# A change to a kernel

A Trainium2 kernel in Tile. Each change is traced through the code before it is run; then its result is given, and at the end why.

## The inputs

From the reference program:

~~~python
D_MODEL = 1024
BATCH = 1
SEQ = 1024
DEPTH = 2
PLE_DIM = 256
GRID_W = 64
N_MIXERS = 2
N_A_LAYERS = (DEPTH + 1) // 2
N_B_LAYERS = DEPTH // 2
SG_CHUNK = 128
SG_INNER = 2 * D_MODEL
SG_GROUPS = 8
NA_HEAD_DIM = 64
NA_HEADS = D_MODEL // NA_HEAD_DIM
NA_WIN_ROWS = 8
NA_WIN_COLS = 16
NA_COL_BLOCK = 16
NA_KEY_COLS = NA_COL_BLOCK + NA_WIN_COLS
FFN_HIDDEN = ((8 * D_MODEL // 3 + 127) // 128) * 128
CONV_WIDTH = 3
DEEPNORM_ALPHA = (2 * DEPTH) ** 0.25
DEEPNORM_BETA = (8 * DEPTH) ** -0.25
LN_EPS = 1e-5
NEG_INF = -1e30
kernel_name = "hybrid_gmlp_natten_convffn_deepnorm_encoder"
_first_inputs = setup_inputs
_narrow_inputs = setup_inputs
~~~

The reference program's inputs, by name, type and shape:

~~~text
x: float32 [1, 1024, 1024]
p: float32 [2, 1, 1024, 256]
sg_w_in: float32 [1, 1024, 4096]
sg_b_in: float32 [1, 4096]
sg_ln_g: float32 [1, 2048]
sg_ln_b: float32 [1, 2048]
sg_w_s: float32 [1, 8, 128, 128]
sg_b_s: float32 [1, 8, 128]
sg_w_out: float32 [1, 2048, 1024]
sg_b_out: float32 [1, 1024]
na_w_qkv: float32 [1, 1024, 3072]
na_b_qkv: float32 [1, 3072]
na_rpb: float32 [1, 16, 15, 31]
na_w_o: float32 [1, 1024, 1024]
na_b_o: float32 [1, 1024]
ln1_g: float32 [2, 1024]
ln1_b: float32 [2, 1024]
ln2_g: float32 [2, 1024]
ln2_b: float32 [2, 1024]
ffn_w_up: float32 [2, 1024, 5632]
ffn_b_up: float32 [2, 5632]
ffn_conv_w: float32 [2, 3, 5632]
ffn_conv_b: float32 [2, 5632]
ffn_w_down: float32 [2, 2816, 1024]
ffn_b_down: float32 [2, 1024]
ple_w_proj: float32 [2, 256, 1024]
ple_w_gate: float32 [2, 1024, 1024]
ple_b_gate: float32 [2, 1024]
~~~

## The kernel

This version passes the check below. Parts that the changes do not touch are left out, as marked.

~~~python
import functools
import math
from contextlib import ExitStack
import concourse.bass as bass
import concourse.tile as tile
from concourse import mybir
from concourse.masks import make_identity
F32 = mybir.dt.float32
F32R = mybir.dt.float32r
AF = mybir.ActivationFunctionType
ALU = mybir.AluOpType
PSUM = bass.MemoryType.PSUM
DRAM = bass.MemoryType.DRAM
P = 128
T = 1024
D = 1024
NT = T // P
ND = D // P
E = 2048
NE = E // P
F = 2816
NF = F // P
R = 3
ALPHA = 4.0 ** 0.25
EPS = 1e-5
BIG = 8e30
C_U = 0
C_UP = 16
C_QKV = C_UP + 2 * 220
C_GATE = C_QKV + 24
C_BO = C_GATE + 16
NCOL = C_BO + 8
(R_BV, R_SG, R_SB, R_BS, R_BOUT) = (0, 2, 4, 6, 7)
R_L = 8
class Trunk:
    def __init__(self, ctx, tc, a, out, dbg=None):
        self.tc, self.nc, self.a, self.out, self.dbg = tc, tc.nc, a, out, dbg
        pool = lambda name, **k: ctx.enter_context(tc.tile_pool(name=name, bufs=1, **k))
        self.cp = pool("cp")
        self.wp = pool("wp")
        self.big = pool("big")
        self.sp = pool("sp")
        self.dp = pool("dp", space=DRAM)
        self.pp = pool("pp", space=PSUM)
        self.n = 0
        self.pend = []
    def name(self, s):
        self.n += 1
        return f"{s}_{self.n}"
    def slot(self, s, dtype):
        return self.big.tile([P, 8, T], dtype, tag=f"big{s}", name=self.name(f"big{s}"))
    def single(self, i, dtype):
        return self.big.tile([P, T], dtype, tag=f"s{i}", name=self.name(f"s{i}"))
    def ps(self):
        return self.pp.tile([P, 2, 512], F32, tag="ps", name=self.name("ps"), bufs=4)
    def bank(self):
        return self.pp.tile([P, 512], F32, tag="ps", name=self.name("bank"), bufs=4)
    def small(self, cols=1):
        return self.sp.tile([P, 64], F32, tag="st", name=self.name("st"), bufs=6)[:, :cols]
    def tmp(self):
        return self.wp.tile([P, T], F32, tag="tmp", name=self.name("tmp"), bufs=1)
    def row(self, i, n=1):
        t = self.wp.tile([P, D], F32, tag="bc", name=self.name("bc"), bufs=3)
        self.nc.sync.dma_start(t, self.a["rows"][i : i + 1, :].broadcast_to([P, D]))
        return t
    def load(self, src):
        t = self.wp.tile([P, T], F32, tag="bc", name=self.name("bc"), bufs=3)
        self.nc.sync.dma_start(t, src)
        return t
    def split(self, hi, lo, x):
        self.nc.scalar.copy(hi, x)
        self.nc.vector.tensor_tensor(lo, x, hi.bitcast(F32), op=ALU.subtract)
    def split2(self, h, l, x):
        self.split(h, l, x)
        return h, l
    def raw(self, src, shape=(P, T)):
        n = math.prod(shape[1:])
        r = self.wp.tile([P, T], F32, tag="wr", name=self.name("wr"), bufs=2)[:, :n]
        v = r if len(shape) == 2 else r.rearrange("p (k f) -> p k f", k=shape[1])
        self.nc.sync.dma_start(v, src)
        return r
    def chunk(self, src, shape=(P, T)):
        r = self.raw(src, shape)
        n = r.shape[1]
        h = self.wp.tile([P, T], F32R, tag="wh", name=self.name("wh"), bufs=3)[:, :n]
        l = self.wp.tile([P, T], F32R, tag="wl", name=self.name("wl"), bufs=3)[:, :n]
        self.split(h, l, r)
        return h, l
    def mm3(self, out, lh, ll, rh, rl, start, stop, more=False):
        mm = functools.partial(self.nc.tensor.matmul, skip_group_check=more)
        mm(out, lh, rh, start=start, stop=False)
        mm(out, lh, rl, start=False, stop=False)
        mm(out, ll, rh, start=False, stop=stop)
    def flush(self):
        while self.pend:
            self.pend.pop(0)()
    def dump(self, key, XH, XL):
        if self.dbg and key in self.dbg:
            self.flush()
            for k in range(8):
                t = self.tmp()
                self.nc.vector.tensor_tensor(t, XH[:, k, :].bitcast(F32), XL[:, k, :].bitcast(F32), op=ALU.add)
                self.nc.sync.dma_start(self.dbg[key][k], t)
    def ws_half(self, ps, w, X, half, ks, first, last, order=None):
        h, l = w
        XH, XL = X
        sl = slice(half * 512, half * 512 + 512)
        for k in ks:
            kb = slice(k * P, k * P + P)
            rh, rl = XH[:, k, sl], XL[:, k, sl]
            out = ps[:, half, :]
            if order:
                rh, rl = order(rh), order(rl)
                out = out.rearrange("p (g r c) -> p g r c", r=8, c=16)
            self.mm3(out, h[:, kb], l[:, kb], rh, rl,
                     start=first and k == ks[0], stop=last and k == ks[-1])
    def ws_blocks(self, srcs, X, evac):
        n0 = 3
        ws = [self.chunk(srcs[j]) for j in range(n0)]
        pss = []
        for j in range(n0):
            pss.append(self.ps())
            self.ws_half(pss[j], ws[j], X, 0, range(8), True, True)
            if self.pend:
                self.pend.pop(0)()
        self.flush()
        for j in range(n0):
            self.ws_half(pss[j], ws[j], X, 1, range(8), True, True)
            evac(j, pss[j])
        for j in range(n0, len(srcs)):
            w = self.chunk(srcs[j])
            ps = self.ps()
            for half in range(2):
                self.ws_half(ps, w, X, half, range(8), True, True)
            evac(j, ps)
    def tm_part1(self, w, y, ks, acc, ring, residual, prep):
        nc = self.nc
        i = ri = 0
        for h in range(2):
            pss = [self.ps() for _ in range(4)]
            for c in range(0, len(ks), 2):
                kk = ks[c : c + 2]
                src = w[h, kk[0] : kk[-1] + 1].rearrange("k p f -> p k f")
                wh, wl = self.chunk(src, (P, len(kk), 512))
                yy = []
                for k in kk:
                    yh, yl = ring(i)
                    i += 1
                    self.split(yh, yl, y(k))
                    yy.append((yh, yl))
                if h == 0:
                    last = c + 2 >= len(ks)
                    while ri < NT and (last or ri < c):
                        residual(ri)
                        ri += 1
# ... lines 156 to 168 left out
    def tm_part2(self, ks, acc, yhl, w2, g, b, X, xb=None, cols=None):
        nc = self.nc
        ys, wts = yhl, w2
        XH, XL = X()
        stats = {}
        def product(t):
            ts = slice(t * P, t * P + P)
            ps = self.ps()
            for h in range(2):
                fs = slice(h * 512, h * 512 + 512)
                for q in range(len(ks)):
                    self.mm3(ps[:, h, :], ys[q][0][:, ts], ys[q][1][:, ts], wts[q][0][:, fs], wts[q][1][:, fs],
                             start=q == 0, stop=q == len(ks) - 1)
            a = acc[:, t, :]
            psf = ps.rearrange("p h f -> p (h f)")
            st = self.small(4)
            nc.vector.scalar_tensor_tensor(a, psf, 1.0, a, op0=ALU.mult, op1=ALU.add, accum_out=st[:, 0:1])
            nc.vector.tensor_scalar(st[:, 1:2], st[:, 0:1], -1.0 / D, None, op0=ALU.mult)
            nc.scalar.activation(psf, a, AF.Square, bias=st[:, 1:2], accum_out=st[:, 2:3])
            nc.gpsimd.tensor_scalar(st[:, 3:4], st[:, 2:3], 1.0 / D, EPS, op0=ALU.mult, op1=ALU.add)
            nc.gpsimd.tensor_tensor(st[:, 3:4], st[:, 3:4], self.mhalf, op=ALU.pow)
            nc.vector.scalar_tensor_tensor(a, a, st[:, 1:2], g, op0=ALU.add, op1=ALU.mult)
            nc.vector.scalar_tensor_tensor(a, a, st[:, 3:4], b, op0=ALU.mult, op1=ALU.add)
# ... lines 192 to 214 left out
        self.pend = [lambda t=t: turn(t) for t in (6, 7)]
        return XH, XL
    def start(self, a, xr, XH, XL):
        nc = self.nc
        r = self.wp.tile([P, T], F32, tag="wr", name="wr0", bufs=2)
        h = self.wp.tile([P, T], F32R, tag="wh", name="wh0", bufs=3)
        l = self.wp.tile([P, T], F32R, tag="wl", name="wl0", bufs=3)
# ... lines 222 to 231 left out
    def gmlp(self):
        nc, a = self.nc, self.a
        XH, XL = self.slot("A", F32R), self.slot("B", F32R)
# ... lines 235 to 238 left out
        vst = self.sp.tile([P, NT, 8], F32, tag="dst", name="vst", bufs=1)
# ... lines 240 to 270 left out
        def vview(v, t):
            return v.rearrange("p (q g) (e f) -> p q g e f", q=2, e=2)[:, :, t // 2, t % 2, :]
        sg = [self.row(R_SG), self.row(R_SB)]
        sg2 = [self.wp.tile([P, D], F32, tag="tmp", name="sg2", bufs=1)]
        nc.sync.dma_start(sg2[0], a["rows"][R_SG + 1 : R_SG + 2, :].broadcast_to([P, D]))
        sg2.append(self.row(R_SB + 1))
        def norm_v(t):
# ... lines 278 to 286 left out
            for v, (g, b) in ((v1, sg), (v2, sg2)):
                vv = vview(v, t)
                nc.vector.scalar_tensor_tensor(vv, vv, st[:, 4:5], g.rearrange("p (q f) -> p q f", q=2), op0=ALU.add, op1=ALU.mult)
                nc.vector.scalar_tensor_tensor(vv, vv, st[:, 7:8], b.rearrange("p (q f) -> p q f", q=2), op0=ALU.mult, op1=ALU.add)
        bs = None
        ws = None
        y = []
        def ublock(j):
            w = self.chunk(a["w_u"][j])
            ps = self.ps()
            for half in range(2):
                self.ws_half(ps, w, (XH, XL), half, range(8), True, True)
            if j < 6:
                dst = self.single(j, F32)
            elif j < 14:
                dst = v1[:, j - 6, :]
            else:
                dst = v2[:, j - 14, :]
            nc.scalar.activation(dst, ps.rearrange("p h f -> p (h f)"), AF.Gelu, bias=self.cols[:, C_U + j : C_U + j + 1])
            y.append(dst)
        def sblock(j):
            nonlocal bs, ws
            if j == 0:
                bs = self.row(R_BS)
            if j % 2 == 0:
                g = j // 2
                wt = self.sp.tile([P, P], F32, tag="wsr", name=self.name("wsr"), bufs=1)
                nc.sync.dma_start(wt, a["w_sT"][g])
                ws = self.sp.tile([P, 2 * P], F32R, tag="wsh", name=self.name("wsh"), bufs=2)
                self.split(ws[:, 0:P], ws[:, P : 2 * P], wt)
            q, f0 = j // 4, (j % 4) * P
            v = v1 if q < 2 else v2
            src = v[:, 4 * (q % 2) : 4 * (q % 2) + 4, :].rearrange("p g (e f) -> p (g e) f", e=2)[:, :, f0 : f0 + P]
            h = self.wp.tile([P, T], F32R, tag="wh", name=self.name("wh"), bufs=3)
            l = self.wp.tile([P, T], F32R, tag="wl", name=self.name("wl"), bufs=3)
            hv, lv = h.rearrange("p (n c) -> p n c", n=8), l.rearrange("p (n c) -> p n c", n=8)
            self.split(hv, lv, src)
            g = j // 2
            z = self.tmp()
            for m in range(2):
                ps = self.ps()
                pv = ps.rearrange("p h (n s t) -> p (h n) s t", n=2, s=2)
                for n in range(4):
                    nb = slice((4 * m + n) * P, (4 * m + n) * P + P)
                    o = ps[:, n // 2, (n % 2) * 256 : (n % 2) * 256 + 256]
                    nc.tensor.matmul(o, h[:, nb], ws, start=True, stop=False)
                    nc.tensor.matmul(o, l[:, nb], ws, start=False, stop=True)
                zv = z[:, m * 512 : m * 512 + 512].rearrange("p (n t) -> p n t", n=4)
                bsv = bs[:, g * P : g * P + P].unsqueeze(1).to_broadcast([P, 4, P])
                nc.vector.tensor_tensor(zv, pv[:, :, 1], bsv, op=ALU.add)
                nc.vector.tensor_tensor(zv, pv[:, :, 0], zv, op=ALU.add)
            nc.gpsimd.tensor_tensor(y[j], y[j], z, op=ALU.mult)
        for j in range(5):
            ublock(j)
# ... lines 341 to 346 left out
        sblock(2)
        sblock(3)
        n = 4
        for j in range(6, 16):
            ublock(j)
            for _ in range(2 if 7 <= j < 9 else 1):
                sblock(n)
                n += 1
        acc = self.slot("A", F32)
        for t in range(NT):
            nc.sync.dma_start(acc[:, t, :], a["x"][t])
        residual = self.residual(acc, R_BOUT)
        return self.finish("B", a["w_out"], lambda k: y[k], NE, acc, residual, 0, lambda: (self.slot("C", F32R), self.slot("D", F32R)))
    def residual(self, acc, row, src=None):
        b = []
        def scale(t):
            if not b:
                b.append(self.row(row))
            if src is not None:
                self.nc.sync.dma_start(acc[:, t, :], src[t])
            self.nc.vector.scalar_tensor_tensor(acc[:, t, :], acc[:, t, :], ALPHA, b[0], op0=ALU.mult, op1=ALU.add)
        return scale
    def finish(self, ringslot, w, y, K, acc, residual, which, X, cols=None, xb=None):
        rg = self.slot(ringslot, F32R)
        first = []
        if xb is None:
            part = lambda: self.wp.tile([P, T], F32R, tag="bc", name=self.name("yf"), bufs=3)
            first = [(part(), part())]
        ring = lambda i: (rg[:, 2 * (i % 4), :], rg[:, 2 * (i % 4) + 1, :]) if i >= len(first) else first[i]
        ks = list(range(K)) if isinstance(K, int) else K
        i0 = 2 * (len(ks) - R)
        yhl, w2 = [], []
        def prep():
            for q, k in enumerate(ks[-R:]):
                r = self.raw(w[:, k].rearrange("h p f -> p h f"), (P, 2, 512))
                yhl.append(ring(i0 + q))
                self.split(*yhl[q], y(k))
                w2.append((self.single(2 * q, F32R), self.single(2 * q + 1, F32R)))
                self.split(*w2[q], r)
        self.tm_part1(w, y, ks[:-R], acc, ring, residual, prep)
        layer, ln2 = divmod(which, 2)
        base = R_L + 5 * layer
        g = self.row(base + (3 if ln2 else 0))
        b = self.row(base + (4 if ln2 else 1))
        if not ln2:
            dr = self.dp.tile([NT, P, D], F32, name=f"xb{layer}")
            self.xb = dr
            xb = xb(dr) if xb else lambda t: dr[t]
        return self.tm_part2(ks[-R:], acc, yhl, w2, g, b, X, xb, cols)
    def seven(self, ps, c, A, B):
        nc = self.nc
        a, b, p5, d = ps
        c1, c2 = c
        def product(out, x, y, fresh):
            (xh, xl), (yh, yl) = A[x], B[y]
            for k in range(4):
                kb = slice(k * P, k * P + P)
                self.mm3(out, xh[:, kb], xl[:, kb], yh[:, k], yl[:, k], fresh and k == 0, k == 3, not fresh)
        def first():
            product(a, "11", "11", True)
            nc.scalar.copy(c1[:, 0:512], a)
        def second():
            product(b, "12", "21", True)
            nc.vector.tensor_tensor(c1[:, 0:512], b, c1[:, 0:512], op=ALU.add)
        def rest():
            product(p5, "S1", "T1", True)
            nc.scalar.copy(c2[:, 512:T], p5)
            product(a, "S2", "T2", False)
            nc.scalar.copy(c1[:, 512:T], a)
            product(d, "22", "T4", True)
            nc.scalar.activation(c2[:, 0:512], d, AF.Copy, scale=-1.0)
            product(p5, "S4", "22", False)
            nc.vector.tensor_tensor(c1[:, 512:T], p5, c1[:, 512:T], op=ALU.add)
        def last():
            product(a, "S3", "T3", False)
            c2v = c2.rearrange("p (h t) -> p h t", h=2)
            nc.vector.tensor_tensor(c2v, a.unsqueeze(1).to_broadcast([P, 2, 512]), c2v, op=ALU.add)
        return first, second, rest, last
    def halves(self, X, Y):
        nc = self.nc
        XH, XL = X
        TH, TL = Y
        for k in range(4):
            x = []
            for kk in (k, k + 4):
                t = self.wp.tile([P, T], F32, tag="bc", name=self.name("xk"), bufs=3)
                nc.vector.tensor_tensor(t, XH[:, kk, :].bitcast(F32), XL[:, kk, :].bitcast(F32), op=ALU.add)
                x.append(t)
            lo, hi = slice(0, 512), slice(512, T)
            t = [self.single(i, F32) for i in (3, 5)]
            t1, t2, t3, t4 = t[0][:, lo], t[0][:, hi], t[1][:, lo], t[1][:, hi]
            tt = nc.vector.tensor_tensor
            tt(t1, x[0][:, hi], x[0][:, lo], op=ALU.subtract)
            tt(t2, x[1][:, hi], t1, op=ALU.subtract)
            tt(t3, x[1][:, hi], x[0][:, hi], op=ALU.subtract)
            tt(t4, t2, x[1][:, lo], op=ALU.subtract)
            for n, kk in enumerate((k, k + 4)):
                self.split(TH[:, kk, :], TL[:, kk, :], t[n])
            yield
    def ffn(self, layer, X, old, new):
# ... lines 447 to 449 left out
        XH, XL = X
        TH, TL = self.slot(new[0], F32R), self.slot(new[1], F32R)
        HF = NF // 2
        yd = {o: [self.dp.tile([n, P, 512], F32, name=f"yd{layer}_{o}_{k}") for k in range(HF)]
# ... lines 454 to 456 left out
        B = {n: (q(XH, i, j), q(XL, i, j)) for n, i, j in (("11", 0, 0), ("21", 1, 0), ("22", 1, 1))}
        B |= {n: (q(TH, i, j), q(TL, i, j)) for n, i, j in (("T1", 0, 0), ("T2", 0, 1), ("T3", 1, 0), ("T4", 1, 1))}
        cnt = {"wh": 0, "wl": 0}
        def part(tag, extra):
            cnt[tag] += 1
            if cnt[tag] % 4 == 0:
                return self.single(extra, F32R)
            return self.wp.tile([P, T], F32R, tag=tag, name=self.name(tag), bufs=3)
        def plain(i):
            return [self.split2(part("wh", 2), part("wl", 4), self.raw(a["w_up"][layer, j])) for j in (i, i + NF)]
        def weights(i):
            r1, r2 = self.raw(a["w_up"][layer, i]), self.raw(a["w_up"][layer, i + NF])
            f = lambda t, h: t[:, 512 * h : 512 * h + 512]
            A = {}
            def both(names, src):
                n = 512 * len(names)
                h, l = part("wh", 2)[:, :n], part("wl", 4)[:, :n]
                self.split(h, l, src)
                for i, nm in enumerate(names):
                    A[nm] = (f(h, i), f(l, i))
            both(("11", "12"), r1)
            s = self.single(3, F32)
            nc.vector.tensor_tensor(f(s, 0), f(r2, 0), f(r2, 1), op=ALU.add)
            nc.vector.tensor_tensor(f(s, 1), f(s, 0), f(r1, 0), op=ALU.subtract)
            both(("S1", "S2"), s)
            both(("22",), f(r2, 1))
            z = self.single(5, F32)
            nc.vector.tensor_tensor(f(z, 1), f(r1, 0), f(r2, 0), op=ALU.subtract)
            nc.vector.tensor_tensor(f(z, 0), f(r1, 1), f(s, 1), op=ALU.subtract)
            both(("S4", "S3"), z)
            return A
        def page():
            return self.wp.tile([P, T], F32, tag="bc", name=self.name("up"), bufs=3)
        def conv(c, x, j):
            nc.scalar.activation(c, x, AF.Identity, bias=self.cvb[layer][:, j : j + 1], scale=col(2, j))
            nc.vector.scalar_tensor_tensor(c[:, 1:T], x[:, 0 : T - 1], col(1, j), c[:, 1:T], op0=ALU.mult, op1=ALU.add)
            nc.vector.scalar_tensor_tensor(c[:, 0 : T - 1], x[:, 1:T], col(3, j), c[:, 0 : T - 1], op0=ALU.mult, op1=ALU.add)
            e = c[:, 0 : T : T - 1]
            nc.vector.tensor_tensor(e, e, self.cve[layer][:, j, :], op=ALU.subtract)
        y = {}
        def store(o, k, x):
            n = x.shape[1] // 512
            nc.sync.dma_start(yd[o][k].rearrange("o p f -> p o f"), x.rearrange("p (o f) -> p o f", o=n))
        lo, hi = slice(0, 512), slice(512, T)
        tt = nc.vector.tensor_tensor
        late = []
        def evac(p, c):
            i = seq[p]
            if late:
                late.pop()()
            ca = y[i] = self.single(p % 2, F32)
            conv(ca, c[0], i)
            nc.scalar.activation(ca, ca, AF.Gelu_apprx_tanh)
            cg = self.tmp()
            conv(cg, c[1], i + NF)
            tt(ca, ca, cg, op=ALU.mult)
            if i < HF:
                return
            k = i - HF
            y1, u = y[k], self.tmp()
            tt(u[:, lo], y1[:, hi], y1[:, lo], op=ALU.subtract)
            tt(u[:, hi], ca[:, hi], u[:, lo], op=ALU.subtract)
            tt(y1[:, hi], ca[:, hi], y1[:, hi], op=ALU.subtract)
            store("B11T3", k, y1)
            store("B21B22", k, ca)
            store("T1T2", k, u)
            def t4():
                tt(ca[:, hi], u[:, hi], ca[:, lo], op=ALU.subtract)
                store("T4", k, ca[:, hi])
            late.append(t4)
        sums = self.halves(X, (TH, TL))
        ws = [plain(seq[0]), plain(seq[1])]
        for i in range(3):
            pss = []
            for w in ws[i]:
                pss.append(self.ps())
                self.ws_half(pss[-1], w, X, 0, range(8), True, True)
                if self.pend:
                    self.pend.pop(0)()
            if i == 0:
                self.flush()
            next(sums)
            for w, ps in zip(ws[i], pss):
                self.ws_half(ps, w, X, 1, range(8), True, True)
            if i == 0:
                next(sums)
                ws.append(plain(seq[2]))
            if i == 2:
                A = weights(seq[3])
            evac(i, [ps.rearrange("p h f -> p (h f)") for ps in pss])
        for i in range(3, NF):
            if i > 3:
                A = weights(seq[i])
            c = page(), page()
            for f in self.seven([self.bank() for _ in range(4)], c, A, B):
                f()
            evac(i, c)
        return self.down(layer, yd, late, old, new)
    def down(self, layer, yd, late, old, new):
        nc, w = self.nc, self.a["w_down"][layer]
        acc = self.slot(old[0], F32)
        residual = self.residual(acc, R_L + 5 * layer + 2, self.xb)
        HF = NF // 2
        Y = {"11": ("B11T3", 0), "T3": ("B11T3", 1), "21": ("B21B22", 0), "22": ("B21B22", 1), "T1": ("T1T2", 0),
             "T2": ("T1T2", 1), "T4": ("T4", 0)}
        rg = S1 = E = None
        S = {}
        st = self.sp.tile([P, NT, 8], F32, tag="dst", name=self.name("dst"), bufs=1)
        n = 0
        tt = nc.vector.tensor_tensor
        def part(tag, cols):
            return self.wp.tile([P, T], F32R, tag=tag, name=self.name(tag), bufs=3)[:, :cols]
        def block(i, j, kk):
            return w[i, kk[0] + HF * j : kk[-1] + 1 + HF * j].rearrange("k p f -> p k f")
        def weights(x, c, kk):
            nonlocal S1, E
            m = 512 * len(kk)
            view = lambda t: t.rearrange("p (k f) -> p k f", k=len(kk))
            if x == "S1":
                return S1[:, c, :m]
            if x in ("S2", "S4"):
                return S[c]
            i, j = (0, 0) if x == "S3" else (int(x[0]) - 1, int(x[1]) - 1)
            r = self.raw(block(i, j, kk), (P, len(kk), 512))
            if x == "22":
                if S1 is None:
                    S1 = self.slot(new[0], F32)
                s = S1[:, c, :m]
                nc.gpsimd.dma_start(view(s), block(1, 0, kk))
                return r, lambda: tt(s, s, r, op=ALU.add)
            if x == "11":
                S[c] = self.single((3, 5, 2, 4, 0, 1)[c], F32)[:, :m]
                return r, lambda: tt(S[c], S1[:, c, :m], r, op=ALU.subtract)
            if x == "12":
                return r, lambda: tt(S[c], r, S[c], op=ALU.subtract)
            if E is None:
                E = self.slot(new[1], F32)
            e = E[:, c, :m]
            nc.sync.dma_start(view(e), block(1, 0, kk))
            tt(e, r, e, op=ALU.subtract)
            return e
        def operands(x, o, c, kk):
            nonlocal n, rg
            m = 512 * len(kk)
            r = weights(x, c, kk)
            r, then = r if isinstance(r, tuple) else (r, None)
            wt = part("wh", m), part("wl", m)
            self.split(*wt, r)
            name, b = Y[o]
            if n and rg is None:
                rg = self.slot(old[1], F32R)
            if n < 2:
                tag, bufs = (("wr", 2), ("bc", 3))[n]
                r = self.wp.tile([P, T], F32, tag=tag, name=self.name("yr"), bufs=bufs)[:, :m]
                for q, k in enumerate(kk):
                    nc.sync.dma_start(r[:, 512 * q : 512 * q + 512], yd[name][k][b])
            else:
                r = rg[:, 6 + n % 2, :m].bitcast(F32)
                for q, k in enumerate(kk):
                    nc.sync.dma_start(r[:, 512 * q : 512 * q + 512], yd[name][k][b])
            yt = (rg[:, 2 * (n % 3), :m], rg[:, 2 * (n % 3) + 1, :m]) if n else (part("wh", m), part("wl", m))
            self.split(*yt, r)
            n += 1
            return wt, yt, then
        def mms(ps, ops, q, t, start, stop, more):
            (wh, wl), (yh, yl) = ops[:2]
            fs = slice(512 * q, 512 * q + 512)
            ts = slice(512 * q + t * P, 512 * q + t * P + P)
            self.mm3(ps[t // 2][:, t % 2, :], yh[:, ts], yl[:, ts], wh[:, fs], wl[:, fs], start, stop, more)
        def product(ps, x, o, fresh=True, hook=None, tail=None):
            last = []
            for c in range(6):
                kk = list(range(2 * c, min(2 * c + 2, HF)))
                ops = operands(x, o, c, kk)
                if c >= 4:
                    last.append((ops, kk))
                else:
                    for q, k in enumerate(kk):
                        for t in range(4):
                            mms(ps, ops, q, t, fresh and k == 0, False, not fresh)
                if ops[2]:
                    ops[2]()
                if hook and c < 5:
                    hook(c)
            for t in range(4):
                for ops, kk in last:
                    for q, k in enumerate(kk):
                        mms(ps, ops, q, t, False, k == HF - 1, not fresh)
                if tail:
                    tail(t)
            if hook:
                hook(5)
        def two(t0, h, ps, op=ALU.add):
            for u in range(2):
                a = acc[:, t0 + 2 * u : t0 + 2 * u + 2, 512 * h : 512 * h + 512]
                nc.vector.tensor_tensor(a, a, ps[u], op=op)
        def one(t, h, ps):
            a = acc[:, t, 512 * h : 512 * h + 512]
            nc.vector.scalar_tensor_tensor(a, ps[t % 4 // 2][:, t % 2, :], 1.0, a, op0=ALU.mult, op1=ALU.add,
                                           accum_out=st[:, t, h : h + 1])
        X = []
        def norm(t):
            a, s = acc[:, t, :], st[:, t, :]
            nc.vector.tensor_scalar(s[:, 2:3], s[:, 0:1], s[:, 1:2], -1.0 / D, op0=ALU.add, op1=ALU.mult)
            nc.scalar.activation(self.tmp(), a, AF.Square, bias=s[:, 2:3], accum_out=s[:, 3:4])
            nc.gpsimd.tensor_scalar(s[:, 4:5], s[:, 3:4], 1.0 / D, EPS, op0=ALU.mult, op1=ALU.add)
            nc.gpsimd.tensor_tensor(s[:, 4:5], s[:, 4:5], self.mhalf, op=ALU.pow)
            nc.vector.scalar_tensor_tensor(a, a, s[:, 2:3], g, op0=ALU.add, op1=ALU.mult)
            nc.vector.scalar_tensor_tensor(a, a, s[:, 4:5], b, op0=ALU.mult, op1=ALU.add)
        def turn(t):
            if not X:
                X.extend([self.slot(new[0], F32R), self.slot(new[1], F32R)])
            a, ts = acc[:, t, :], slice(t * P, t * P + P)
            pt = self.ps().rearrange("p h f -> p (h f)")
            for k in range(8):
                nc.tensor.transpose(pt[:, k * P : k * P + P], a[:, k * P : k * P + P], self.ident)
            xh, xl = X[0][:, :, ts], X[1][:, :, ts]
            pv = pt.rearrange("p (k t) -> p k t", k=8)
            nc.scalar.copy(xh, pv)
            nc.vector.tensor_tensor(xl, pv, xh.bitcast(F32), op=ALU.subtract)
        def hook4(c):
            if c == 1:
                late.pop()()
        def hook6(c):
            if c < 4:
                residual(4 + c)
            elif c == 4:
                two(0, 1, B, ALU.subtract)
        banks = lambda: [self.ps() for _ in range(2)]
        B = banks()
        product(B, "22", "T4", hook=hook4)
        A = banks()
        product(A, "11", "11", hook=lambda c: residual(c) if c < 4 else None)
        two(0, 0, A)
        product(A, "S2", "T2", False, hook=hook6)
        two(4, 0, A)
        B = banks()
# ... lines 694 to 699 left out
        two(4, 1, A)
        base = R_L + 5 * layer
        g, b = self.row(base + 3), self.row(base + 4)
        B = banks()
        product(B, "S1", "T1", hook=lambda c: norm(c) if c < 4 else None, tail=lambda t: one(4 + t, 1, B))
        def tail(t):
            one(4 + t, 0, B)
            norm(4 + t)
        product(B, "S4", "22", False, hook=lambda c: turn(c) if c < 4 else None, tail=tail)
        self.pend = [lambda t=t: turn(t) for t in range(4, 8)]
        return X
    def ple(self, layer, X, new):
        nc, a = self.nc, self.a
        XH, XL = X
        ph, pl = [], []
        for k in range(2 if new else 0):
            r = self.load(a["pT"][layer, k])
            h, l = self.single(2 * k, F32R), self.single(2 * k + 1, F32R)
            self.split(h, l, r)
            ph.append(h)
            pl.append(l)
        if new:
            NH, NL = self.slot(new[0], F32R), self.slot(new[1], F32R)
            xres = self.dp.tile([NT, P, D], F32, name="xres")
        wpj = self.single(5, F32R) if new else None
        def proj(j):
            if not new:
                return self.load(self.pj[j])
            r = self.raw(a["w_proj"][layer, j], (P, 256))
            c = 512 * (j % 2)
            w = wpj[:, c : c + 256], wpj[:, c + 256 : c + 512]
            self.split(*w, r)
            pj = self.ps()
            for half in range(2):
                sl = slice(half * 512, half * 512 + 512)
                for k in range(2):
                    kb = slice(k * P, k * P + P)
                    self.mm3(pj[:, half, :], w[0][:, kb], w[1][:, kb], ph[k][:, sl], pl[k][:, sl], k == 0, k == 1)
            return pj.rearrange("p h f -> p (h f)")
        def evac(j, ps, pj, sl=slice(0, T)):
            s = self.tmp()[:, sl]
            x = self.single(4 if new else (j + sl.start // 512) % 4, F32)[:, sl]
            nc.gpsimd.tensor_tensor(x, XH[:, j, sl].bitcast(F32), XL[:, j, sl].bitcast(F32), op=ALU.add)
            psf = ps.rearrange("p h f -> p (h f)")[:, sl]
            c = C_GATE + 8 * layer + j
            nc.scalar.activation(s, psf, AF.Sigmoid, bias=self.cols[:, c : c + 1])
            nc.vector.tensor_tensor(s, s, pj[:, sl], op=ALU.mult)
            nc.vector.tensor_tensor(x, x, s, op=ALU.add)
            if not new:
                nc.sync.dma_start(self.out[j][:, sl], x)
                return
            self.split(NH[:, j, :], NL[:, j, :], x)
            nc.scalar.activation(x, x, AF.Identity, bias=self.cols[:, C_BO + j : C_BO + j + 1], scale=ALPHA)
            self.pend.append(lambda: turn(j, x))
        def turn(j, x):
            pt = self.ps()
            ptf = pt.rearrange("p h f -> p (h f)")
            for t in range(NT):
                tb = slice(t * P, t * P + P)
                nc.tensor.transpose(ptf[:, tb], x[:, tb], self.ident)
            o = self.wp.tile([P, T], F32, tag="bc", name=self.name("bc"), bufs=3)
            nc.scalar.copy(o, ptf)
            nc.sync.dma_start(xres[:, :, j * P : j * P + P].rearrange("t p f -> p t f"), o.rearrange("p (t f) -> p t f", t=NT))
        w0, p0 = [], []
        for j in range(3):
            w0.append(self.chunk(a["w_gate"][layer, j]))
            p0.append(self.ps())
            self.ws_half(p0[j], w0[j], X, 0, range(8), True, True)
            if self.pend:
                self.pend.pop(0)()
        self.flush()
        for j in range(8):
            if j == 7 and not new:
                pj = proj(j)
                w = self.chunk(a["w_gate"][layer, j])
                for half in range(2):
                    ps = self.ps()
                    self.ws_half(ps, w, X, half, range(8), True, True)
                    evac(j, ps, pj, slice(half * 512, half * 512 + 512))
                break
            if j < 3:
                w, ps = w0[j], p0[j]
            else:
                w, ps = self.chunk(a["w_gate"][layer, j]), self.ps()
                self.ws_half(ps, w, X, 0, range(8), True, True)
            self.ws_half(ps, w, X, 1, range(8), True, True)
            pj = proj(j)
            self.flush()
            evac(j, ps, pj)
        if new:
            self.xres = xres
            return NH, NL
    def attention(self, X, free, old):
        nc, a = self.nc, self.a
        fa, fb = self.slot(free[0], F32), self.slot(free[1], F32R)
        qk = [self.single(i, F32R) for i in range(6)]
        oT = self.dp.tile([7, P, T], F32, name="oT")
        fa = fa.rearrange("p k f -> p (k f)")
        pair = lambda i: fa[:, 768 * i : 768 * i + 768].rearrange("p (c k) -> p c k", c=2)
        mk = [pair(i) for i in range(3)]
        for i in range(3):
            nc.sync.dma_start(mk[i], a["masks"][2 * i : 2 * i + 2].rearrange("c p k -> p c k"))
        fb = fb.rearrange("p k f -> p (k f)")
        fv = fb[:, 0:4096].rearrange("p (b e s d) -> p b e s d", e=2, s=2, d=64)
        fp = fb[:, 4096:7168].rearrange("p (n b s q) -> p n b s q", n=2, s=2, q=P)
        osum = self.wp.tile([P, 2, 512], F32, tag="bc", name="osum", bufs=3)
        XH, XL = X
        st = {}
        def order(x):
            return x.rearrange("p (r g c) -> p g r c", r=8, c=16)
        def block(j, end, order=None):
            w = self.chunk(a["w_qkv"][j])
            ps = self.ps()
            for half in range(2):
                for k0 in range(8):
                    self.ws_half(ps, w, X, half, [k0], k0 == 0, k0 == 7, order)
                    if half == 1 and k0 == 7:
                        end(j % 8, ps)
                    yield
        def filler():
            for hp in range(1, 8):
                yield from block(hp, end_q, order)
                yield from block(16 + hp, end_v)
                yield from block(8 + hp, end_k)
            self.pj = self.dp.tile([8, P, T], F32, name="pj")
            ws = [self.chunk(a["w_proj"][1, j], (P, 256)) for j in range(2)]
            pc = self.slot(old[0], F32R)
            pt = [(qk[0], qk[1]), (pc[:, 0, :], pc[:, 1, :])]
            for k in range(2):
                self.split(*pt[k], self.raw(a["pT"][1, k]))
            for j in range(8):
                wh, wl = ws[j]
                ps = self.ps()
                for k in range(2):
                    kb = slice(k * P, k * P + P)
                    for half in range(2):
                        sl = slice(half * 512, half * 512 + 512)
                        self.mm3(ps[:, half, :], wh[:, kb], wl[:, kb], pt[k][0][:, sl], pt[k][1][:, sl], k == 0, k == 1)
                        yield
                if j + 2 < 8:
                    ws.append(self.chunk(a["w_proj"][1, j + 2], (P, 256)))
                t = self.wp.tile([P, T], F32, tag="bc", name=self.name("pj"), bufs=3)
                nc.scalar.copy(t, ps.rearrange("p h f -> p (h f)"))
                nc.sync.dma_start(self.pj[j], t)
        def end_q(hp, ps):
            qh, ql = qk[2 * (hp % 2)], qk[2 * (hp % 2) + 1]
            self.evac_hl(ps, qh, ql, C_QKV + hp)
            st["q", hp] = (qh, ql)
        def end_v(hp, ps):
            vT = [fa[:, c : c + 16 * n].rearrange("p (r c) -> p r c", c=n)
                  for c, n in ((6144, 24), (6528, 24), (6912, 32), (7424, 32))]
            b = self.cols[:, C_QKV + 16 + hp : C_QKV + 17 + hp]
            pv = ps.rearrange("p h (r c) -> p (h r) c", c=64)
            for v, k0 in enumerate((0, 40, 8, 24)):
                src = pv[:, :, k0 : k0 + vT[v].shape[2]]
                if v < 2:
                    nc.scalar.activation(vT[v], src, AF.Identity, bias=b)
                else:
                    nc.vector.tensor_scalar(vT[v], src, b, None, op0=ALU.add)
        def end_k(hp, ps):
            kh, kl = qk[4], qk[5]
            self.evac_hl(ps, kh, kl, C_QKV + 8 + hp)
            st["k", hp] = (kh, kl)
        def do_vt(hp):
            for v, (base, m) in enumerate(((6144, 96), (6912, 128))):
                ptf = self.ps().rearrange("p h f -> p (h f)")
                for i in range(8):
                    c = base + i * m
                    nc.tensor.transpose(ptf[0:m, i * P : i * P + P], fa[:, c : c + m], self.ident)
                vv = fv[0:m, 8 * v : 8 * v + 8]
                self.split(vv[:, :, :, 0], vv[:, :, :, 1], ptf[0:m].rearrange("p (b e d) -> p b e d", e=2, d=64))
        def logits(hp, t):
# ... lines 872 to 888 left out
            L = pair(3 + (8 * hp + t) % 3)
# ... lines 890 to 904 left out
        def turn(hp, t):
            L = st.pop(("L", hp, t))
            ptf = self.ps().rearrange("p h f -> p (h f)")
            m = 96 if t % 4 in (0, 3) else 128
            for b in range(3):
                for e in range(2):
                    c = b * 256 + e * 128
                    nc.tensor.transpose(ptf[0:m, c : c + P], L[:, e, b * m : b * m + m], self.ident)
            ph = fp[0:m, t % 2]
            self.split(ph[:, :, 0], ph[:, :, 1], ptf[0:m, 0:768].rearrange("p (b q) -> p b q", q=P))
            st["p", hp, t] = ptf, ph
# ... lines 916 to 938 left out
        def load_g(hp):
            g = self.wp.tile([P, T], F32, tag="bc", name=self.name("g"), bufs=3)
            nc.sync.dma_start(g, a["rpb"][hp])
            nc.gpsimd.tensor_scalar(g, g, 8.0, None, op0=ALU.mult)
            st["g", hp] = g.rearrange("p (e r c) -> p e r c", e=2, r=16)
# ... lines 944 to 950 left out
        for i, (w, ps) in enumerate(blocks):
# ... lines 952 to 981 left out
        acc = self.slot(old[0], F32)
        residual = lambda t: nc.sync.dma_start(acc[:, t, :], grid[t // 4, t % 4])
        yo = st["yo"]
        def cols(XX, t):
            return XX.rearrange("p k (rt r ct c) -> p k rt r ct c", rt=2, r=8, ct=4)[:, :, t // 4, :, t % 4, :]
        def dst(dr):
            gd = dr.rearrange("t p f -> (t p) f").rearrange("(rt r ct c) f -> rt ct r c f", rt=2, r=8, ct=4)
            return lambda t: gd[t // 4, t % 4]
        return self.finish(free[0], a["w_o"], lambda k: yo[:, k, :], ND, acc, residual, 2,
                           lambda: (self.slot(free[1], F32R), self.slot(old[1], F32R)), cols=cols, xb=dst)
    def evac_hl(self, ps, hi, lo, c):
        b = self.cols[:, c : c + 1]
        psf = ps.rearrange("p h f -> p (h f)")
        self.nc.scalar.activation(hi, psf, AF.Identity, bias=b)
        self.nc.vector.scalar_tensor_tensor(lo, psf, b, hi.bitcast(F32), op0=ALU.add, op1=ALU.subtract)
    def consts(self):
        nc = self.nc
        self.ident = self.cp.tile([P, P], F32, name="ident")
        make_identity(nc, self.ident)
        self.mhalf = self.cp.tile([P, 1], F32, name="mhalf")
        nc.gpsimd.memset(self.mhalf, -0.5)
        self.cols = self.cp.tile([P, NCOL], F32, name="cols")
        nc.sync.dma_start(self.cols, self.a["cols"])
    def convs(self):
        nc = self.nc
        self.cvb, self.cve = [], []
        for layer in range(2):
            s = lambda i: self.cols[:, C_UP + 220 * layer + 44 * i : C_UP + 220 * layer + 44 * i + 44]
            cb = self.cp.tile([P, 44], F32, name=f"cvb{layer}")
            ce = self.cp.tile([P, 44, 2], F32, name=f"cve{layer}")
# ... lines 1012 to 1019 left out
    def run(self):
        X = self.gmlp()
        self.dump("ln1_0", *X)
        X = self.ffn(0, X, "CD", "AB")
        self.dump("ln2_0", *X)
        X = self.ple(0, X, "CD")
        self.dump("x_1", *X)
        X = self.attention(X, "AB", "CD")
        self.dump("ln1_1", *X)
        X = self.ffn(1, X, "BD", "AC")
        self.dump("ln2_1", *X)
        self.ple(1, X, None)
NAMES = ["xT", "x", "pT", "w_v", "w_u", "w_sT", "w_out", "w_up", "w_down", "w_gate", "w_proj", "w_qkv", "w_o",
# ... lines 1033 to 1042 left out
    def tm(w):
        k, n = w.shape
        return c(w.reshape(k // P, P, n // 512, 512).transpose(2, 0, 1, 3))
    def ws(w):
        k, n = w.shape
        return c(w.reshape(k // P, P, n // P, P).transpose(2, 1, 0, 3)).reshape(n // P, P, k)
# ... lines 1049 to 1053 left out
    gate, proj = np.asarray(i["ple_w_gate"]), np.asarray(i["ple_w_proj"])
# ... lines 1055 to 1092 left out
def kernel(**inputs):
# ... lines 1094 to 1098 left out
    a = {n: nc.dram_tensor(f"in_{n}", arrays[n].shape, mybir.dt.from_np(arrays[n].dtype), kind="ExternalInput").ap()
         for n in NAMES}
    out = nc.dram_tensor("out_0", (8, P, T), F32, kind="ExternalOutput").ap()
# ... lines 1102 to 1108 left out
~~~

## The check

Each version is built for the chip and then run in the instruction-level simulator with its race detector on. The run must end, and the outputs must be finite and agree with the reference within bounds. A version can fail by a data race, a semaphore race, a deadlock, NaN or inf, wrong values, a read of memory that it has not written, or a refusal by the build. The simulator fills memory that was never written with NaN and refuses most reads of bytes that still belong to an earlier tile. Tile gives a tile its slot at its first write; tiles of one tag take their slots in the order in which the code first writes them, while other ready work may be reordered; a deadlock over slots is found when the kernel is built.

## Change 1, to the kernel above

~~~diff
--- before.py
+++ after.py
@@ -77,7 +77,8 @@
         n = math.prod(shape[1:])
         r = self.wp.tile([P, T], F32, tag="wr", name=self.name("wr"), bufs=2)[:, :n]
         v = r if len(shape) == 2 else r.rearrange("p (k f) -> p k f", k=shape[1])
-        self.nc.sync.dma_start(v, src)
+        if src is not None:
+            self.nc.sync.dma_start(v, src)
         return r
     def chunk(self, src, shape=(P, T)):
         r = self.raw(src, shape)
@@ -362,9 +363,10 @@
         def scale(t):
             if not b:
                 b.append(self.row(row))
+            x = acc[:, t, :]
             if src is not None:
-                self.nc.sync.dma_start(acc[:, t, :], src[t])
-            self.nc.vector.scalar_tensor_tensor(acc[:, t, :], acc[:, t, :], ALPHA, b[0], op0=ALU.mult, op1=ALU.add)
+                x = self.raw(src[t])
+            self.nc.vector.scalar_tensor_tensor(acc[:, t, :], x, ALPHA, b[0], op0=ALU.mult, op1=ALU.add)
         return scale
     def finish(self, ringslot, w, y, K, acc, residual, which, X, cols=None, xb=None):
         rg = self.slot(ringslot, F32R)
@@ -577,27 +579,33 @@
             if x in ("S2", "S4"):
                 return S[c]
             i, j = (0, 0) if x == "S3" else (int(x[0]) - 1, int(x[1]) - 1)
-            r = self.raw(block(i, j, kk), (P, len(kk), 512))
+            if n < 2:
+                r = self.raw(block(i, j, kk), (P, len(kk), 512))
+            else:
+                if E is None:
+                    E = self.slot(new[1], F32)
+                r = E[:, n % 6, :m]
+                nc.sync.dma_start(view(r), block(i, j, kk))
             if x == "22":
                 if S1 is None:
                     S1 = self.slot(new[0], F32)
                 s = S1[:, c, :m]
-                nc.gpsimd.dma_start(view(s), block(1, 0, kk))
-                return r, lambda: tt(s, s, r, op=ALU.add)
+                z = self.wp.tile([P, T], F32, tag="bc", name=self.name("w21"), bufs=3)[:, :m]
+                nc.gpsimd.dma_start(view(z), block(1, 0, kk))
+                return r, lambda: tt(s, z, r, op=ALU.add)
             if x == "11":
                 S[c] = self.single((3, 5, 2, 4, 0, 1)[c], F32)[:, :m]
                 return r, lambda: tt(S[c], S1[:, c, :m], r, op=ALU.subtract)
             if x == "12":
                 return r, lambda: tt(S[c], r, S[c], op=ALU.subtract)
-            if E is None:
-                E = self.slot(new[1], F32)
-            e = E[:, c, :m]
+            e = E[:, 6 + n % 2, :m]
             nc.sync.dma_start(view(e), block(1, 0, kk))
             tt(e, r, e, op=ALU.subtract)
             return e
         def operands(x, o, c, kk):
             nonlocal n, rg
             m = 512 * len(kk)
+            yr = self.raw(None, (P, len(kk), 512)) if n == 0 else None
             r = weights(x, c, kk)
             r, then = r if isinstance(r, tuple) else (r, None)
             wt = part("wh", m), part("wl", m)
@@ -606,8 +614,7 @@
             if n and rg is None:
                 rg = self.slot(old[1], F32R)
             if n < 2:
-                tag, bufs = (("wr", 2), ("bc", 3))[n]
-                r = self.wp.tile([P, T], F32, tag=tag, name=self.name("yr"), bufs=bufs)[:, :m]
+                r = yr if n == 0 else self.wp.tile([P, T], F32, tag="bc", name=self.name("yr"), bufs=3)[:, :m]
                 for q, k in enumerate(kk):
                     nc.sync.dma_start(r[:, 512 * q : 512 * q + 512], yd[name][k][b])
             else:
@@ -624,24 +631,27 @@
             ts = slice(512 * q + t * P, 512 * q + t * P + P)
             self.mm3(ps[t // 2][:, t % 2, :], yh[:, ts], yl[:, ts], wh[:, fs], wl[:, fs], start, stop, more)
         def product(ps, x, o, fresh=True, hook=None, tail=None):
-            last = []
+            last, then = [], None
             for c in range(6):
                 kk = list(range(2 * c, min(2 * c + 2, HF)))
                 ops = operands(x, o, c, kk)
+                if then:
+                    then()
+                then = ops[2]
                 if c >= 4:
                     last.append((ops, kk))
                 else:
                     for q, k in enumerate(kk):
                         for t in range(4):
                             mms(ps, ops, q, t, fresh and k == 0, False, not fresh)
-                if ops[2]:
-                    ops[2]()
                 if hook and c < 5:
                     hook(c)
             for t in range(4):
                 for ops, kk in last:
                     for q, k in enumerate(kk):
                         mms(ps, ops, q, t, False, k == HF - 1, not fresh)
+                if t == 0 and then:
+                    then()
                 if tail:
                     tail(t)
             if hook:
@@ -736,13 +746,14 @@
                     kb = slice(k * P, k * P + P)
                     self.mm3(pj[:, half, :], w[0][:, kb], w[1][:, kb], ph[k][:, sl], pl[k][:, sl], k == 0, k == 1)
             return pj.rearrange("p h f -> p (h f)")
-        def evac(j, ps, pj, sl=slice(0, T)):
-            s = self.tmp()[:, sl]
+        def evac(j, parts, pj, sl=slice(0, T)):
+            s = self.tmp()
             x = self.single(4 if new else (j + sl.start // 512) % 4, F32)[:, sl]
             nc.gpsimd.tensor_tensor(x, XH[:, j, sl].bitcast(F32), XL[:, j, sl].bitcast(F32), op=ALU.add)
-            psf = ps.rearrange("p h f -> p (h f)")[:, sl]
             c = C_GATE + 8 * layer + j
-            nc.scalar.activation(s, psf, AF.Sigmoid, bias=self.cols[:, c : c + 1])
+            for ps, ss in parts:
+                nc.scalar.activation(s[:, ss], ps, AF.Sigmoid, bias=self.cols[:, c : c + 1])
+            s = s[:, sl]
             nc.vector.tensor_tensor(s, s, pj[:, sl], op=ALU.mult)
             nc.vector.tensor_tensor(x, x, s, op=ALU.add)
             if not new:
@@ -760,32 +771,43 @@
             o = self.wp.tile([P, T], F32, tag="bc", name=self.name("bc"), bufs=3)
             nc.scalar.copy(o, ptf)
             nc.sync.dma_start(xres[:, :, j * P : j * P + P].rearrange("t p f -> p t f"), o.rearrange("p (t f) -> p t f", t=NT))
-        w0, p0 = [], []
-        for j in range(3):
-            w0.append(self.chunk(a["w_gate"][layer, j]))
-            p0.append(self.ps())
-            self.ws_half(p0[j], w0[j], X, 0, range(8), True, True)
-            if self.pend:
-                self.pend.pop(0)()
-        self.flush()
+        full = lambda ps: [(ps.rearrange("p h f -> p (h f)"), slice(0, T))]
+        w0 = [self.chunk(a["w_gate"][layer, j]) for j in range(3)]
+        p0 = {}
+        for half in range(2):
+            sl = slice(half * 512, half * 512 + 512)
+            for j in range(3):
+                if j % 2 == 0:
+                    ps = self.ps()
+                p0[j, half] = ps[:, j % 2, :]
+                for k in range(8):
+                    kb = slice(k * P, k * P + P)
+                    self.mm3(p0[j, half], w0[j][0][:, kb], w0[j][1][:, kb], XH[:, k, sl], XL[:, k, sl], k == 0, k == 7)
+                if half == 0 and self.pend:
+                    self.pend.pop(0)()
+            self.flush()
         for j in range(8):
+            if j < 3:
+                parts = [(p0[j, h], slice(512 * h, 512 * h + 512)) for h in range(2)]
+                pj = proj(j)
+                self.flush()
+                evac(j, parts, pj)
+                continue
             if j == 7 and not new:
                 pj = proj(j)
                 w = self.chunk(a["w_gate"][layer, j])
                 for half in range(2):
                     ps = self.ps()
                     self.ws_half(ps, w, X, half, range(8), True, True)
-                    evac(j, ps, pj, slice(half * 512, half * 512 + 512))
+                    sl = slice(half * 512, half * 512 + 512)
+                    evac(j, [(ps[:, half, :], sl)], pj, sl)
                 break
-            if j < 3:
-                w, ps = w0[j], p0[j]
-            else:
-                w, ps = self.chunk(a["w_gate"][layer, j]), self.ps()
-                self.ws_half(ps, w, X, 0, range(8), True, True)
+            w, ps = self.chunk(a["w_gate"][layer, j]), self.ps()
+            self.ws_half(ps, w, X, 0, range(8), True, True)
             self.ws_half(ps, w, X, 1, range(8), True, True)
             pj = proj(j)
             self.flush()
-            evac(j, ps, pj)
+            evac(j, full(ps), pj)
         if new:
             self.xres = xres
             return NH, NL
~~~

### Trace

1. The diff in order.
 - `raw`: skips its DMA when `src is None`; tag `wr`, bufs 2.
 - `residual`: with a source, the row block goes to a `wr` tile and the STT writes `acc[:, t, :]` from it.
 - `weights` in `down`: from n = 2 on, blocks load into `E[:, n % 6]` (slot `new[1]`). "22" puts its second block in a `bc` tile `z`. "S3" uses `E[:, 6 + n % 2]`.
 - `operands`: `yr` comes from `raw(None)` at n = 0 and from `bc` at n = 1.
 - `product`: `then` runs one chunk later, the last one at t == 0.
 - `ple` `evac`: takes a list of `(psum, slice)` parts; `s` is a whole `tmp`.
 - `ple` head: three gate blocks, half 0 for all and then half 1, two blocks to a `ps` tile (tag `ps`, bufs 4); `evac` for j < 3 follows `proj(j)`.

2. Does `raw(None)` leave bytes read before a write? `yr` is created at n = 0 with kk = [0, 1]; the loop writes columns 0:512 and 512:1024 by DMA from `yd[name][k][b]` before `split(*yt, r)` reads them. The width is 1024, so all of it is covered. It closes.

3. `wr` order in the first product: first writes are r0, yr0, r1, on two slots. r0 is now read by `then(0)`, which stands after `operands` of c = 1, where r1 is first written. Does r1 wait for something that waits for r1? yr0 is freed by its own split. Should r1 need r0's slot instead, `then(0)` needs only z0, r0 and the S1 slot, none of which depends on r1, and other ready work may go ahead of it. No cycle.

4. `bc` in the same product: z0, z1, yr1, z2 in order on three slots. The earlier holders, the two pages of the last `evac`, are read by convs before `down`. z2 can follow `then(0)` (z0) or yr1's split. z3 follows `then(1)`. The row `b[0]` of `residual` comes in product "11", after `then(5)` of "22" at t == 0. It closes.

5. `E` indices: n at the `weights` call is 2..5 for the rest of "22", giving slices 2, 3, 4, 5; "11" has n = 6..11, slices 0..5. A slice read by a late `then` is not the next chunk's slice, and slice reuse within one tile is ordered by Tile's tracking. For "S3", r uses a slice 0..5 and e uses 6 or 7, so they do not overlap. `E` takes the slot of TL, whose last readers are the matmuls of `seven`, already issued. The slot is asked for again by `turn` in "S4", where the weights come from `S[c]`. The lines 694 to 699 are left out and are not guessed at.

6. Late `then` values: `S1[:, c]` is complete before "11" starts, because `if t == 0 and then` runs inside "22". For c = 5 only 512 columns are written and the readers take `:m` with m = 512. `S[c]` of "11" is likewise complete before "S2". The closures bind c, r, s and z per call. It closes.

7. `residual` in `down`: `acc` is now first written by the STT, with x a `[P, T]` F32 SBUF tile; operands are legal on VectorE. In `gmlp`, `src` is None, so x is `acc`, loaded from `a["x"]`. It closes.

8. `ple` head, half 0: j = 0 makes ps tile A, block 0 in `A[:, 0]` and block 1 in `A[:, 1]`; j = 2 makes B, in `B[:, 0]`. Each `[:, j % 2, :]` is 512 F32, one 2 KiB bank, so the accumulation groups stay in separate banks, as the Trainium skill's PSUM page asks of groups that each begin with a start and are open at once. For layer 0, `pend` holds turns 4..7: three pop after j = 0, 1, 2, and `self.flush()` runs the last before half 1, which reads columns 512:1024. Those turn tiles are transient and are released by their scalar copy and vector subtract. The X columns are written in time.

9. Half 1: j = 0 makes C (blocks 0 and 1), j = 2 makes D. Held now, with no reader issued yet: A, B, C, D. The tag has `bufs=4`. How many are needed next? With `new` set (`self.ple(0, X, "CD")`), j = 0 calls `proj(0)`, which executes `pj = self.ps()`: a fifth tile of tag `ps`. The previous code held three `ps` tiles plus one `pj`, exactly four.

10. Can one of A..D be released without `pj` of j = 0?
 - A and C are read by the sigmoids of j = 0 and of j = 1, as both blocks share them.
 - B and D are read by the sigmoids of j = 2 only.
 - The sigmoids of j = 0 can run: they write s0, `self.tmp()`, tag `tmp`, `bufs=1`. A and C still await j = 1.
 - The sigmoids of j = 1 write s1, also tag `tmp`, which needs s0 released.
 - s0 is last read by `tensor_tensor(x, x, s)`, which follows `tensor_tensor(s, s, pj[:, sl])`. That one needs the `proj(0)` matmuls, hence a `ps` slot.
 - B and D await s2, behind s1 in the same tag.

 So `pj`(0) waits for A (or B, C, D), A waits for s1, s1 waits for s0, and s0 waits for `pj`(0). The cycle is closed.

11. Could reordering break it? Free scheduling cannot help: the first writes of `tmp` go s0, s1, s2, and one slot exists. `pj`(0) is in PSUM and cannot take another tag. Nor can `self.flush()` before `evac` help: `pend` is empty at j = 0. The cycle involves only slots and data dependencies, so it holds on every schedule.

12. The remaining path, layer 1 (`new` None): `proj` loads from DRAM into `bc`, so no fifth tile is needed and the four drain as j = 0, 1, 2 proceed. At j = 7, `evac` takes `ps[:, half, :]` for the half that was written, and s is sliced to the same columns. Only layer 0 is affected.

13. Weighing: the `down` changes close on the printed lines, and no race or stale read was met. The layer 0 gate head needs five `ps` tiles with four slots, and the single `tmp` slot blocks the only releases. The forecast is a deadlock over slots, found when the kernel is built, before any value is computed.

Verdict before the run: it deadlocks (chance of passing: 3 in 100).

### Result

The version deadlocked.

~~~text
DeadlockException: Deadlock detected!
Tile bigA_1010_9157 (needed by I-9166, InstDMACopy from kernel.py::823) is waiting for a slot of tag 'bigA' of pool 'big' (bufs=1); all of that tag's slots are held by bigA_898_8136.
Tile tmp_952_8643 (needed by I-8646, InstActivation from kernel.py::755) is waiting for a slot of tag 'tmp' of pool 'wp' (bufs=1); all of that tag's slots are held by tmp_946_8604.
Tile s4_953_8644 (needed by I-8645, InstTensorTensor from kernel.py::752) is waiting for a slot of tag 's4' of pool 'big' (bufs=1); all of that tag's slots are held by s4_947_8605.
Tile wr_970_8785 (needed by I-8786, InstDMACopy from kernel.py::81) is waiting for a slot of tag 'wr' of pool 'wp' (bufs=2); all of that tag's slots are held by wr_954_8653, wr_964_8747.
Tile ps_945_8591 (needed by I-8592, InstMatmult from kernel.py::92) is waiting for a slot of tag 'ps' of pool 'pp' (bufs=4); all of that tag's slots are held by ps_936_8395, ps_939_8466, ps_942_8513, ps_943_8562.
If the tiles on a line above must be live at the same time, raise bufs= for their tag or give some of them another tag.
  line 1124, in kernel: with tile.TileContext(nc) as tc:
~~~

## Why change 1 failed

Another version passed the same check. Against the failing version:

~~~diff
--- before.py
+++ after.py
@@ -773,22 +773,30 @@
             nc.sync.dma_start(xres[:, :, j * P : j * P + P].rearrange("t p f -> p t f"), o.rearrange("p (t f) -> p t f", t=NT))
         full = lambda ps: [(ps.rearrange("p h f -> p (h f)"), slice(0, T))]
         w0 = [self.chunk(a["w_gate"][layer, j]) for j in range(3)]
-        p0 = {}
-        for half in range(2):
+        pu, pv, pw = self.ps(), None, None
+        def part(j, half):
+            nonlocal pv, pw
             sl = slice(half * 512, half * 512 + 512)
-            for j in range(3):
-                if j % 2 == 0:
-                    ps = self.ps()
-                p0[j, half] = ps[:, j % 2, :]
-                for k in range(8):
-                    kb = slice(k * P, k * P + P)
-                    self.mm3(p0[j, half], w0[j][0][:, kb], w0[j][1][:, kb], XH[:, k, sl], XL[:, k, sl], k == 0, k == 7)
-                if half == 0 and self.pend:
-                    self.pend.pop(0)()
-            self.flush()
+            if j == 2:
+                pv = pv or self.ps()
+                ps = pv[:, half, :]
+            else:
+                if half:
+                    pw = pw or self.ps()
+                ps = (pw if half else pu)[:, j, :]
+            for k in range(8):
+                kb = slice(k * P, k * P + P)
+                self.mm3(ps, w0[j][0][:, kb], w0[j][1][:, kb], XH[:, k, sl], XL[:, k, sl], k == 0, k == 7)
+            return ps, sl
+        p0 = []
+        for j in range(3):
+            p0.append(part(j, 0))
+            if self.pend:
+                self.pend.pop(0)()
+        self.flush()
         for j in range(8):
             if j < 3:
-                parts = [(p0[j, h], slice(512 * h, 512 * h + 512)) for h in range(2)]
+                parts = [p0[j], part(j, 1)]
                 pj = proj(j)
                 self.flush()
                 evac(j, parts, pj)
~~~

In layer 0's `ple`, the version fills four `ps` tiles before any `evac`. `ps_936` and `ps_942` hold both halves of blocks 0 and 1, and `ps_939` and `ps_943` hold those of block 2. The tag has `bufs=4`.

For j = 0, `proj(0)` then calls `pj = self.ps()`. This is `ps_945`, a fifth tile, wanted by `I-8592` while those four hold every slot.

The two shared tiles also need block 1's sigmoids. Those write `tmp_952`, which waits for `tmp_946` (tag `tmp`, `bufs=1`). That tile is last read in `evac(0)`, after `tensor_tensor(s, s, pj[:, sl])`, so it needs `pj`. Block 2's tiles sit behind the same `tmp` order. `s4_953` waiting for `s4_947` also hangs on `evac(0)`, but block 1's sigmoids do not need it; `wr_970` and `bigA_1010` queue behind.

The deciding rule is in the code (`bufs=4`, `bufs=1`) and in Tile's slot order, and the message prints both ends.

The repair cures it. `pu` holds half 0 of blocks 0 and 1 and `pv` is block 2's, while `part(j, 1)` is called inside the j loop, so only `pw` is added before `proj(0)`. That makes three tiles plus `pj`, exactly four.

On a chip. The build stops while the instructions are being ordered, so no program exists and nothing reaches a chip.

The trace in hindsight. Steps 9 to 11 decided it: four tiles held, `proj(0)` asking for a fifth, and the single `tmp` slot blocking their release. The message confirms both links. Recounted, the names fit: four pending turns take 937, 938, 940 and 941 between the held tiles, and 945 is `pj` of j = 0. Step 10 left out tag `s4`, whose wait the message also prints; the cycle closes without it. 

Step 5 set the "S3" lines 694 to 699 aside as left out; the passing version keeps the `down` changes, so the check's pass covers them. Of step 12, that pass covers the `j == 7` path, which the repair leaves alone; that layer 1's four tiles drain follows from the code but was not run, since the repair rewrote the head for both layers.

To carry over. When accumulations are regrouped so that two blocks share a PSUM tile, count the tiles held at the first new request of that tag, and check whether any can be released without that request, following single-slot tags such as `tmp`.
